# A change to a kernel

A Trainium2 kernel in raw Bass. Each change is traced through the code before it is run; then its result is given, and at the end why.

## The inputs

From the reference program:

~~~python
D_MODEL = 1024
BATCH = 1
SEQ = 512
DEPTH = 2
N_EVEN = (DEPTH + 1) // 2
N_ODD = DEPTH // 2
D_FF = 2816
RMS_EPS = 1e-6
ROPE_THETA = 10000.0
GLA_HEADS = 4
GLA_DK = 64
GLA_DV = 128
GLA_GATE_RANK = 16
GLA_GATE_TAU = 16.0
GLA_CHUNK = 64
POOL_WINDOWS = (2, 4, 8, 16)
POOL_GROUPS = 4
POOL_GROUP_DIM = 128
POOL_DIM = POOL_GROUPS * POOL_GROUP_DIM
ATT_HEADS = 8
ATT_KV_HEADS = 2
ATT_HEAD_DIM = 128
IDX_HEADS = 4
IDX_DIM = 64
TOPK_MAX = 256
Q_BLOCK = 128
EVEN_SIZES = (GLA_HEADS * GLA_DK, GLA_HEADS * GLA_DK, GLA_HEADS * GLA_DV, GLA_HEADS * GLA_DV, GLA_GATE_RANK, POOL_DIM)
EVEN_IN = sum(EVEN_SIZES)
EVEN_SPLITS = tuple(int(s) for s in np.cumsum(EVEN_SIZES)[:-1])
EVEN_MIX = GLA_HEADS * GLA_DV + POOL_DIM
ODD_SIZES = (ATT_HEADS * ATT_HEAD_DIM, ATT_KV_HEADS * ATT_HEAD_DIM, ATT_KV_HEADS * ATT_HEAD_DIM, IDX_HEADS * IDX_DIM, IDX_DIM, IDX_HEADS)
ODD_IN = sum(ODD_SIZES)
ODD_SPLITS = tuple(int(s) for s in np.cumsum(ODD_SIZES)[:-1])
CHUNK = 64
def setup_inputs(seed=0):
    out = dict(first_inputs(seed))
    for name, value in second_inputs(seed + 1).items():
        if name != "x":
            out[name + "_2"] = value
    return out
def setup_inputs(seed=0):
    import zlib
    import numpy as np
    out = dict(_drawn_inputs(seed))
    spreads = {}
    factors = {'ffn1_norm': 3.213,
     'ffn2_norm': 4.175,
     'gla_out_norm': 14.901,
     'pool_scale': 10.645,
     'final_norm': 2.782,
     'ada_b_2': 3.18,
     'a_norm_w_2': 3.113,
     'b_qn_w_2': 8.0,
     'b_kn_w_2': 8.0}
    for name, (base, spread) in spreads.items():
        noise = np.random.default_rng([zlib.crc32(name.encode()), seed]).standard_normal(out[name].shape)
        drawn = base * np.exp(spread * noise) if base else spread * noise
        out[name] = __import__('jax').numpy.asarray(drawn.astype(out[name].dtype))
    for name, factor in factors.items():
        out[name] = (out[name] * factor).astype(out[name].dtype)
    return out
~~~

## The kernel

This version passes the check below. Parts that the changes do not touch are left out, as marked.

~~~python
from contextlib import ExitStack
import concourse.bass as bass
from concourse import mybir
ALU = mybir.AluOpType
ACT = mybir.ActivationFunctionType
AX = mybir.AxisListType
F32 = mybir.dt.float32
F32R = mybir.dt.float32r
I32 = mybir.dt.int32
P = 128
T = 512
D = 1024
KT = D // P
TT = T // P
# ... lines 15 to 17 left out
NEG = -1.0e30
TAKEN = -3.0e38
# ... lines 20 to 26 left out
ATT_HEADS, ATT_KV, ATT_DH = 8, 2, 128
IDX_HEADS, IDX_DIM, TOPK = 4, 64, 128
# ... lines 29 to 33 left out
RAW, SPLIT, BANKS = 4, 4, 4
AHEAD = 3
# ... lines 36 to 38 left out
DSA_P = 16
# ... lines 40 to 60 left out
R_GLAN, R_POOLS, R_GATEB, R_GDNN, R_C, R_QN, R_KN, R_INV128, R_INV64 = 80, 84, 88, 90, 91, 99, 100, 101, 102
R_CONV, R_ADAB = P, 2 * P
class Steps:
    def __init__(self, sem, names, lead=0):
        self.sem, self.names, self.n, self.lead = sem, list(names), len(names), lead
        self.at = {name: k + 1 + lead for k, name in enumerate(self.names)}
        assert len(self.at) == self.n
        self.next = 0
    def done(self, name):
        assert self.names[self.next % self.n] == name, (name, self.names[self.next % self.n])
        self.next += 1
        return self.sem, 1
    def after(self, name, turn=0):
        return self.sem, turn * self.n + self.at[name]
    def turns_before(self, turn):
        return self.sem, turn * self.n + self.lead
def col(i, n=1, step=T):
    return bass.ds(i * step, n * step)
def first_and_second_block(nc, a, out):
    with ExitStack() as ctx:
        def sem(name):
            return ctx.enter_context(nc.semaphore(name))
        cursor = [16512]
        def sb(name, cols, dt=F32, parts=P):
# ... lines 85 to 88 left out
        x_hi, x_lo = sb("x_hi", KT * T, F32R), sb("x_lo", KT * T, F32R)
# ... lines 90 to 92 left out
        sumsq, rstd = sb("sumsq", T), sb("rstd", T)
        arena = cursor[0]
        cursor[0] += 48 * T * 4
        def tile(name, k, n=1, dt=F32):
            assert k + n <= 48
            return nc.alloc_sbuf_tensor_at(name, [P, n * T], dt, offset=arena + k * T * 4)
        h_hi, h_lo = tile("h_hi", 0, FT, F32R), tile("h_lo", FT, FT, F32R)
# ... lines 100 to 108 left out
        ident_r, ones_r, causal_r = sb("ident_r", P, F32R), sb("ones_r", P, F32R), sb("causal_r", P, F32R)
        fox_pick = sb("fox_pick", FOX_HEADS)
        ident, ones, ones64 = sb("ident", P), sb("ones", P), sb("ones64", P)
        swap128, swap64 = sb("swap128", P), sb("swap64", P)
        above_big, in_block, off_block = sb("above_big", P), sb("in_block", P), sb("off_block", P)
        par = sb("par", 3 * P)
# ... lines 115 to 123 left out
        std4, rs4 = (small[:, 56 + 8 * k:64 + 8 * k] for k in range(2))
# ... lines 125 to 127 left out
        sw = sb("sw", KT)
# ... lines 129 to 132 left out
        bank = [ctx.enter_context(nc.psum_tensor(f"bank{k}", [P, T], F32)) for k in range(8)]
# ... lines 134 to 137 left out
        block_done = sem("block_done")
        tile_free = sem("tile_free")
# ... lines 140 to 160 left out
        def load_raw(sp, raw, src, i=0, n=0, cols=(0, P), kts=KT):
# ... lines 162 to 164 left out
        def load(sp, b, src, i=0, n=0, cols=(0, P), kts=KT):
            load_raw(sp, raw_of(b), src, i, n, cols, kts)
# ... lines 167 to 178 left out
        def split_hi(act, b, i=0, n=0, raws=None):
            raw = raw_of(b)
            act.wait_ge(*loaded(raw, i, n if raws is None else raws))
            act.wait_ge(block_done, b + 1 + i * n)
            act.activation(w_hi[b % SPLIT][:], w_raw[raw % RAW][:], ACT.Copy).then_inc(w_hi_done, 1)
        def split_lo(dve, b, i=0, n=0):
            dve.wait_ge(w_hi_done, b + 1 + i * n)
            s = b % SPLIT
            dve.tensor_tensor(w_lo[s][:], w_raw[raw_of(b) % RAW][:], w_hi[s][:].bitcast(F32), ALU.subtract).then_inc(w_lo_done, 1)
        def products(pe, b, out, rhs_hi, rhs_lo, kts, first, last, i=0, n=0, part=None, parts=2, raws=None):
# ... lines 189 to 200 left out
        def x_of(buf):
            return lambda kt: buf[:, kt * T:kt * T + T]
        def weight_cols(w, i, k0=0, k1=KT):
            return w.rearrange("(k p) n -> p k n", p=P)[:, k0:k1, i]
# ... lines 205 to 214 left out
        def project_sp(sp, w, b0, count, col0):
            in_turns(sp, count, lambda u, i, n: load(sp, b0 + u, weight_cols(w, bass.ds(col0 + u * P + i * (n * P), P)), i, n))
        def project_act(act, b0, count):
            in_turns(act, count, lambda u, i, n: split_hi(act, b0 + u + AHEAD, i, n))
        def project_pe(pe, run, b0, t0, count, r=None):
# ... lines 220 to 240 left out
        def project_dve(dve, b0, t0, count, take):
            def one(u, i, n):
                split_lo(dve, b0 + u + AHEAD, i, n)
                dve.wait_ge(block_done, SPLIT + b0 + u + 1 + i * n)
                take(u + i * n, bank[(t0 + u) % BANKS][:]).then_inc(tile_free, 1)
            in_turns(dve, count, one)
# ... lines 247 to 273 left out
        def down_dve(dve, b0, t0, kts, scale, after=None):
# ... lines 275 to 371 left out
            def after(k):
                fold_hi(act, gain, k, ready, count0)
                square_act(act, r, k, ready, count0)
# ... lines 375 to 390 left out
        def folded_dve(dve, r):
            spread_dve(dve, r)
            dve.wait_ge(rstd_done, r + 1)
# ... lines 394 to 401 left out
            def low(k):
                dve.wait_ge(x_hi_done, KT * run + k + 1)
                hi = x_hi[:, k * T:k * T + T].bitcast(F32)
                dve.scalar_tensor_tensor(x_lo[:, k * T:k * T + T], xn[k % 2][:], shift[:, k:k + 1], hi,
                                         ALU.add, ALU.subtract).then_inc(x_ready, 1)
# ... lines 407 to 606 left out
        def gla_pe(pe, run, r):
# ... lines 608 to 647 left out
            for h in range(4):
# ... lines 649 to 651 left out
                for c in range(GLA_CH):
# ... lines 653 to 656 left out
                    if c:
                        mm = pe.matmul(bank[6 + h % 2][:, x], G.states[m][r, c * P:c * P + P], G.q[m][r, x], start=False, stop=c % 2 == 1)
# ... lines 659 to 776 left out
        def gla_pool(pool):
# ... lines 778 to 782 left out
            for g in range(POOL_GROUPS):
                pool.wait_ge(*gla_taken(13 + g))
                src = G.u[g]
                for d in range(g + 1):
                    w, dst = 2 ** d, G.win[d % 2]
# ... lines 788 to 790 left out
                    src = dst
# ... lines 792 to 800 left out
        nmax, rowsum, rinv = (small[:, 8 + 8 * k:16 + 8 * k] for k in range(3))
        def pipelined(units, first, second, third, between=None):
# ... lines 803 to 814 left out
        def ahead(units, first, second, between=None):
# ... lines 816 to 824 left out
        def att_names(units):
# ... lines 826 to 831 left out
        def att_pe(pe, S, turn, units, width, scores, values, p, pT, between=None, out_free=None):
# ... lines 833 to 836 left out
            def turned(u):
# ... lines 838 to 840 left out
                for j in range(width(u) // P):
                    mm = pe.transpose(bank[6][:, j * P:j * P + P], p[u % 2][:, j * P:j * P + P], ident[:])
                mm.then_inc(*S.pe.done(f"pt{u}"))
            def value(u):
                pe.wait_ge(*S.act.after(f"pc{u}", turn))
                if u == 0 and out_free:
                    pe.wait_ge(*out_free)
                out, n = values(u)
                for j in range(width(u) // P):
                    mm = pe.matmul(out, n(j), pT[u % 2][:, j * P:j * P + P], start=j == 0, stop=(j + 1) * P == width(u))
                mm.then_inc(*S.pe.done(f"pv{u}"))
            pipelined(units, score, turned, value, between)
        def att_dve(dve, S, turn, units, width, scale, between=None):
            def top(u):
                dve.wait_ge(*S.pe.after(f"s{u}", turn))
                dve.tensor_reduce(rowsum[:, u:u + 1], bank[4 + u % 2][:, 0:width(u)], AX.X, ALU.max).then_inc(*S.dve.done(f"mx{u}"))
                dve.wait_ge(*S.dve.after(f"mx{u}", turn))
                dve.tensor_scalar(nmax[:, u:u + 1], rowsum[:, u:u + 1], -scale, None, ALU.mult).then_inc(*S.dve.done(f"nm{u}"))
            def inverse(u):
                dve.wait_ge(*S.act.after(f"ex{u}", turn))
                dve.reciprocal(rinv[:, u:u + 1], rowsum[:, u:u + 1]).then_inc(*S.dve.done(f"ri{u}"))
            ahead(units, top, inverse, between)
        def att_act(act, S, turn, units, width, scale, p, pT, between=None):
            def exponentials(u):
                act.wait_ge(*S.dve.after(f"nm{u}", turn))
                act.activation(p[u % 2][:, 0:width(u)], bank[4 + u % 2][:, 0:width(u)], ACT.Exp, bias=nmax[:, u:u + 1],
                               scale=scale, accum_out=rowsum[:, u:u + 1]).then_inc(*S.act.done(f"ex{u}"))
            def copies(u):
                act.wait_ge(*S.pe.after(f"pt{u}", turn))
                if u >= 2:
                    act.wait_ge(*S.pe.after(f"pv{u - 2}", turn))
                act.activation(pT[u % 2][:, 0:width(u)], bank[6][:, 0:width(u)], ACT.Copy).then_inc(*S.act.done(f"pc{u}"))
            pipelined(units, exponentials, copies, None, between)
        def att_pool(pool, S, turn, units, width, p):
            for u in range(units):
                pool.wait_ge(*S.dve.after(f"ri{u}", turn))
# ... lines 877 to 974 stand in the diff
                    for g in range(2):
# ... lines 976 to 1038 stand in the diff
                dve.tensor_scalar(S.turns_[:], S.turns_[:], -ROUND, None, ALU.add).then_inc(*s.done(f"whole{m}"))
                dve.wait_ge(*s.after(f"whole{m}"))
                for k, c in enumerate((PI_A, PI_B, PI_C)):
# ... lines 1042 to 1065 stand in the diff
                        dve.wait_ge(*s.after(f"ac{t}{h - 1}"))
                        dve.scalar_tensor_tensor(S.work[t][:], r, w, S.work[t][:], ALU.mult, ALU.add).then_inc(*s.done(f"ac{t}{h}"))
                dve.wait_ge(*s.after(f"ac{t}{IDX_HEADS - 1}"))
                x = slice(t * P, t * P + P)
# ... lines 1070 to 1123 stand in the diff
        class Gdn:
            b0, t0 = BASE["gdn"]
            o = tile("gdn_o", 0, 16)
            qT, kT, k_tok, gates = tile("gdn_qT", 16), tile("gdn_kT", 17), tile("gdn_k_tok", 20), tile("gdn_gates", 21)
            zs = [tile(f"gdn_zs{h}", 18 + h) for h in range(2)]
            vb, kdec, qdec, attnT, E, Pw, W1, W2, W3, W4, W5 = (
                [tile(f"gdn_{n}{h}", 23 + 11 * h + k) for h in range(2)]
                for k, n in enumerate(("vb", "kdec", "qdec", "attnT", "E", "P", "W1_", "W2_", "W3_", "W4_", "W5_")))
            kbg = E
            vT = [tile(f"gdn_vT{h}", 45 + h) for h in range(2)]
            gsel = [sumsq, rstd]
            beta, g, kd, egl, bexp, negb, eg, diff = (gdn_cols[:, 64 * k:64 * k + 64] for k in range(8))
            conv_to = [qT, kT, vT[0], vT[1]]
            raw, x, ax, ex = W1[0], W2[0], W3[0], W4[0]
            reset, last_row = W5[0], W1[1]
            prep_pe = Steps(sem("gdn_prep_pe"), ["turn", "last"])
            prep_act = Steps(sem("gdn_prep_act"), ["beta", "x", "ax", "ex", "ln", "ea", "eg", "egl", "kd"])
            prep_dve = Steps(sem("gdn_prep_dve"), ["sp", "g", "cum", "last_row", "beta", "gt", "diff", "bexp", "negb"])
            prep_pool = Steps(sem("gdn_prep_pool"), ["gates", "ones", "reset"])
            end_act = Steps(sem("gdn_end_act"), [f"hi{k}" for k in range(16)])
            end_dve = Steps(sem("gdn_end_dve"), [f"lo{k}" for k in range(16)])
        class GdnNext:
            act = Steps(sem("gdn_next_act"), [f"cw{u}" for u in range(4)] + [f"cs{u}" for u in range(4)])
            dve = Steps(sem("gdn_next_dve"), [f"c{n}{u}" for u in range(4) for n in "ab"])
        GDN_QUARTERS = ["y1", "at", "y2", "y4", "p1", "p2", "p3", "q3", "g1", "g2", "v1", "f4", "v2", "tt", "wt", "vn0"]
        class GdnTurn:
            pe = Steps(sem("gdn_pe"), ["sum_q", "sum_k", "vt_0", "vt_1", "gb_0", "gb_1", "kt", "kk", "qk"]
                       + both(["y1", "at", "x2", "y2", "x4", "y4", "y8", "p1", "p2", "p3", "q3", "f", "g1", "f2", "g2", "v1", "f4", "v2", "tt", "wt"])
                       + [n for t in range(TT) for n in both([f"vn{t}"]) + [f"{n}{t}_{h}" for h in range(2) for n in (["o", "ds"] if t < TT - 1 else ["o"])]]
                       + both(["sum"]))
            act = Steps(sem("gdn_act"), ["sq_k", "sq_q", "sd_k", "sd_q", "eg_0", "eg_1", "kc"]
                        + both(["dec", "y1", "at", "y2", "y4", "y8", "q3", "g1", "g2", "f4", "tt", "wt"])
# ... lines 1156 to 1192 left out
        def gdn_pe(pe, run):
# ... lines 1194 to 1198 left out
            for t in range(TT):
                mm = pe.transpose(bank[6][:, t * 48:t * 48 + 48], G.gates[0:48, t * P:t * P + P], ident[0:48, 0:48])
# ... lines 1201 to 1204 left out
            def four(out, lhs, rhs, step):
                for t in range(TT):
                    x = slice(t * P, t * P + P)
                    mm = pe.matmul(out[:, x], lhs[:, x], rhs[:, x], start=True, stop=True)
                mm.then_inc(*H.pe.done(step))
            def turned(out, x, step):
                for t in range(TT):
                    c = slice(t * P, t * P + P)
                    mm = pe.transpose(out[:, c], x[:, c], ident[:])
                mm.then_inc(*H.pe.done(step))
            def project(m, u, i, part=None):
                if not part:
                    pe.wait_ge(tile_free, G.t0 + 1 + 6 * m + u + 1 + i * 12)
                products(pe, gdn_block(m, u), gdn_bank(m, u)[:], x_of(x_hi), x_of(x_lo), range(KT), True, True, i, 12, part, 4)
            for u in range(4):
                project(0, u, 0)
            def turn(j, i, m, last):
                act, dve, pool = ((lambda n, S=S: pe.wait_ge(*S.after(n, j))) for S in (H.act, H.dve, H.pool))
                def quarter(step):
                    if not last:
                        u, part = divmod(GDN_QUARTERS.index(step), 4)
# ... lines 1226 to 1323 left out
                for t in range(TT):
                    x = slice(t * P, t * P + P)
                    for h in range(2):
# ... lines 1327 to 1330 left out
                        mm = pe.matmul(vn, G.W4[h][:, x], G.vb[h][:, x], start=True, stop=t == 0)
                        if t:
                            mm = pe.matmul(vn, G.W2[h][:, x], S, start=False, stop=True)
# ... lines 1334 to 1468 left out
            dve.scalar_tensor_tensor(G.x[r, :], G.x[r, :], 0.0, G.ax[r, :], ALU.max, ALU.add).then_inc(*s.done("sp"))
# ... lines 1470 to 1509 left out
                def done(step):
                    return H.dve.done(step)
# ... lines 1512 to 1684 left out
        def fox_next_pe(pe, u, j, m, i):
            F, N = Fox, FoxNext
            def project(k, part=None):
                if not part:
                    pe.wait_ge(tile_free, F.t0 + 1 + 4 * m + k + 1 + i * 8)
                products(pe, fox_block(m, k), fox_bank(m, k)[:], x_of(x_hi), x_of(x_lo), range(KT), True, True, i, 8, part)
# ... lines 1691 to 1703 left out
        def fox_next_act(act, u, j, m, i):
            F, N = Fox, FoxNext
# ... lines 1706 to 1718 left out
        def fox_next_dve(dve, u, j, m, i):
            F, N = Fox, FoxNext
# ... lines 1721 to 1738 left out
        def fox_pe(pe, run):
            F, N, H = Fox, FoxNext, FoxTurn
# ... lines 1741 to 1752 left out
                def values(u):
                    h, t = divmod(u, TT)
                    return (bank[7][64 * h:64 * h + 64, t * P:t * P + P],
                            lambda k: F.v_tok[m][:, k * P + 64 * h:k * P + 64 * h + 64])
# ... lines 1757 to 1799 left out
            dve.tensor_copy(F.c_parts[64:P, :], F.cum[64:P, :]).then_inc(*s.done("high"))
# ... lines 1801 to 1814 left out
                dve.tensor_tensor(h_lo[:, col(j)], F.gated[:], h_hi[:, col(j)].bitcast(F32), ALU.subtract).then_inc(*H.dve.done("lo"))
            fox_turns(dve, turn)
            down_dve(dve, F.b0 + FOX_P, F.t0 + FOX_P, KT, mod[:, 5 * KT:6 * KT], after)
        def fox_pool(pool):
            F, H = Fox, FoxTurn
# ... lines 1820 to 1969 left out
            def after(k):
                act.wait_ge(tile_free, resid("fox") + k)
                x = slice(k * T, k * T + T)
                act.activation(y_T[:, x], hres[:, x], ACT.Copy, scale=gain[:, k:k + 1]).then_inc(out_normed, 1)
                square_act(act, r, k, tile_free, resid("fox"))
# ... lines 1975 to 2110 left out
~~~

## The check

Each version is built for the chip and then run in the instruction-level simulator with its race detector on. The run must end, and the outputs must be finite and agree with the reference within bounds. A version can fail by a data race, a semaphore race, a deadlock, NaN or inf, wrong values, a read of memory that it has not written, or a refusal by the build. The simulator fills memory that was never written with NaN and refuses most reads of bytes that still belong to an earlier tile.

## Change 1, to the kernel above

~~~diff
--- before.py
+++ after.py
@@ -877,98 +877,127 @@
                 x = p[u % 2][:, 0:width(u)]
                 pool.tensor_tensor(x, x, rinv[:, u:u + 1].to_broadcast([P, width(u)]), ALU.mult).then_inc(*S.pool.done(f"pn{u}"))
         dsa_qkv = tile("dsa_qkv", 30, 12)
+        DSA_UNITS, DSA_GROUP, DSA_LEAD = TT * ATT_HEADS, ATT_HEADS // ATT_KV, 3
+        DSA_BESIDE = [0, 0, 0, 0, 5, 10, 15, 19, 23, 27, 31, 34, 37]
+        dsa_late = ["k0", "k1"] + [f"q{h}" for h in range(ATT_HEADS)]
+        dsa_swaps = [[r for n, r in enumerate(dsa_late) if max(n + 1, 3) == d] for d in range(12)]
+        dsa_cols = tile("dsa_cols", 42)
+        DSA_ROUNDS = TOPK // 8
         class Dsa:
             b0, t0 = BASE["dsa"]
             kk, wi, qi = tile("dsa_kk", 8), tile("dsa_wi", 9), [tile(f"dsa_qi{m}", 10 + m) for m in range(2)]
-            qkv = dsa_qkv
-            k, v = ([dsa_qkv[:, n * T:n * T + T] for n in range(n0, n0 + 2)] for n0 in (8, 10))
+            q, k, v = ([dsa_qkv[:, n * T:n * T + T] for n in range(n0, n1)] for n0, n1 in ((2, 10), (0, 2), (10, 12)))
             cos, sin = [tile(f"dsa_cos{m}", 12 + m) for m in range(2)], [tile(f"dsa_sin{m}", 14 + m) for m in range(2)]
             bias = [tile(f"dsa_bias{t}", 16 + t, dt=F32R) for t in range(TT)]
             v_tok = tile("dsa_v_tok", 20, 2)
             work = [None, tile("dsa_work1", 42), tile("dsa_work2", 43), tile("dsa_work3", 46)]
-            relu = [tile(f"dsa_relu{m}", 44 + m) for m in range(2)]
-            part = [tile(f"dsa_part{m}", 47 - 4 * m) for m in range(2)]
-            part2 = [tile(f"dsa_part2{m}", 44 + m) for m in range(2)]
-            q_now = [tile(f"dsa_q_now{h}", 42 + 4 * h) for h in range(2)]
-            p, pT = [tile(f"dsa_p{m}", 8 + m) for m in range(2)], [tile(f"dsa_pT{m}", 10 + m) for m in range(2)]
+            relu = [tile(f"dsa_relu{m}", 20 + m) for m in range(2)]
+            part = [tile(f"dsa_part{m}", (47, 46)[m]) for m in range(2)]
+            part2 = [tile(f"dsa_part2{m}", (45, 21)[m]) for m in range(2)]
+            straight = [tile(f"dsa_straight{m}", (47, 44)[m]) for m in range(2)]
+            turned = [tile(f"dsa_turned{m}", (13, 15)[m]) for m in range(2)]
+            p, pT = [tile(f"dsa_p{m}", 8 + m) for m in range(4)], [tile("dsa_pT0", 45), sumsq]
+            nmax, negmax, rowsum, rinv = (dsa_cols[:, DSA_UNITS * k:DSA_UNITS * k + DSA_UNITS] for k in range(4))
             pos = nc.alloc_sbuf_tensor_at("dsa_pos", [P, T], I32, offset=arena + 42 * T * 4)
-            posf, ang, turns_ = tile("dsa_posf", 43), tile("dsa_ang", 44), tile("dsa_turns", 45)
+            posf, ang, turns_ = tile("dsa_posf", 43), tile("dsa_ang", 16), tile("dsa_turns", 17)
             wi_tok, top8 = small[:, 32:48], small[:, 48:56]
             ropes = ["kk", "qi0", "qi1"]
-            late = ["k0", "k1"] + [f"q{h}" for h in range(ATT_HEADS)]
-            rounds = TOPK // 8
+            late = dsa_late
             pos_loaded = sem("dsa_pos_loaded")
-            pe = Steps(sem("dsa_pe"), ["wt"] + [f"sw_{n}" for n in ropes] + [f"is{t}{h}" for t in range(1, TT) for h in range(IDX_HEADS)]
-                       + [f"sw_{r}" for r in late] + ["vt0", "vt1"])
-            act = Steps(sem("dsa_act"), [f"{n}{m}" for m in range(2) for n in ("sin", "abs", "cos")]
-                        + [f"rl{t}{h}" for t in range(1, TT) for h in range(IDX_HEADS)] + ["vt0", "vt1"])
-            dve = Steps(sem("dsa_dve"), ["posf"] + [f"{n}{m}" for m in range(2) for n in ("ang", "near", "whole", "r1", "r2", "r3", "r4")]
-                        + ["wt"] + [f"{n}_{r}" for r in ("kk", "qi0", "qi1") for n in ("sw", "add")]
+            pe = Steps(sem("dsa_pe"), ["sw_kk", "sw_qi0", "sw_qi1", "wt"]
+                       + [n for d in range(12) for n in [f"is{d + 1}{h}" for h in range(IDX_HEADS) if d < TT - 1]
+                          + [f"sw_{r}" for r in dsa_swaps[d]]] + ["vt0", "vt1"])
+            act = Steps(sem("dsa_act"), ["sin1", "abs1", "cos1", "sin0", "abs0", "cos0"]
+                        + [n for d in range(12) for n in [f"rl{d + 1}{h}" for h in range(IDX_HEADS) if d < TT - 1]
+                           + [f"sw_{r}" for r in dsa_swaps[d]]] + ["vt0", "vt1", "vt2", "vt3"])
+            dve = Steps(sem("dsa_dve"), ["posf"] + [f"{n}1" for n in ("ang", "near", "whole", "r1", "r2", "r3", "r4")] + ["sw_kk", "add_kk", "sw_qi0", "add_qi0", "sw_qi1", "add_qi1", "wt"]
+                        + [f"{n}0" for n in ("ang", "near", "whole", "r1", "r2", "r3", "r4")] + ["cos", "sin", "bias0"]
                         + [n for t in range(1, TT) for n in [f"ac{t}{h}" for h in range(IDX_HEADS)] + [f"diag{t}"] + [f"rest{t}"] * (t < TT - 1)]
-                        + [f"{n}{t}_{k}" for t in range(1, TT) for k in range(TOPK // 8) for n in ("top", "out")]
-                        + ["bias0", "bias1", "bias2", "bias3"] + [f"{n}_{r}" for r in late for n in ("sw", "add")])
-            pool = Steps(sem("dsa_pool"), [f"cos_{r}" for r in ropes + late])
-        class DsaPair:
-            n = att_names(2 * TT)
-            pe = Steps(sem("dsa_pair_pe"), n["pe"], len(n["pe"]))
-            act = Steps(sem("dsa_pair_act"), n["act"] + ["hi_0", "hi_1"])
-            dve = Steps(sem("dsa_pair_dve"), n["dve"] + ["lo_0", "lo_1"], 1)
-            pool = Steps(sem("dsa_pair_pool"), ["q_0", "q_1"] + n["pool"])
+                        + [n for t in range(1, TT) for n in [f"{n}{t}_{k}" for k in range(TOPK // 8) for n in ("top", "out")] + [f"bias{t}"]])
+            pool = Steps(sem("dsa_pool"), [f"cos_{r}" for r in ropes] + [f"{n}_{r}" for r in late for n in ("cos", "sin", "add")])
+        class DsaAtt:
+            units, groups = range(DSA_UNITS), range(DSA_UNITS // DSA_GROUP)
+            pe = Steps(sem("dsa_att_pe"), [f"s{u}" for u in range(DSA_LEAD)]
+                       + [n for u in units for n in [f"s{u + DSA_LEAD}"] * (u + DSA_LEAD < DSA_UNITS) + [f"pt{u}"] + [f"pv{u - 1}"] * (u > 0)]
+                       + [f"pv{DSA_UNITS - 1}"])
+            act = Steps(sem("dsa_att_act"), [f"ex{u}" for u in range(2)]
+                        + [n for u in units for n in [f"ex{u + 2}"] * (u + 2 < DSA_UNITS) + [f"pc{u}"]
+                           + [f"hi{u // DSA_GROUP - 1}"] * (u >= DSA_GROUP and u % DSA_GROUP == 1)] + [f"hi{DSA_UNITS // DSA_GROUP - 1}"])
+            dve = Steps(sem("dsa_att_dve"), [n for u in range(2) for n in (f"mx{u}", f"nm{u}")]
+                        + [n for u in units for n in [f"ri{u}"] + [f"mx{u + 2}", f"nm{u + 2}"] * (u + 2 < DSA_UNITS)
+                           + [f"lo{u // DSA_GROUP - 1}"] * (u >= DSA_GROUP and u % DSA_GROUP == 2)] + [f"lo{DSA_UNITS // DSA_GROUP - 1}"])
+            pool = Steps(sem("dsa_att_pool"), [f"pn{u}" for u in units])
         def dsa_taken(k):
             return tile_free, BANKS + Dsa.t0 + k + 1
-        def dsa_pairs(eng, body):
-            for g in range(ATT_KV):
-                with eng.Fori(0, ATT_HEADS // ATT_KV // 2) as i:
-                    body(i + g * (ATT_HEADS // ATT_KV // 2), g)
-        def dsa_keys(u):
-            return (u % TT + 1) * P
-        def dsa_out(h):
-            return bank[(7, 1)[h]]
+        def dsa_keys(t):
+            return (t + 1) * P
+        def dsa_unit(u):
+            t, h = divmod(u, ATT_HEADS)
+            return t, h, h // DSA_GROUP, dsa_keys(t)
         def dsa_sp(sp):
             b0, w = Dsa.b0, a["odd_w_in"][0]
             ki = weight_cols(w, slice(1792, 1856))
             load_pair(sp, b0, 0, ((ki, (0, 64)), (ki, (64, P))))
-            load(sp, b0 + 1, weight_cols(w, slice(1856, 1860)), cols=(0, 4))
             for m in range(2):
-                load(sp, b0 + 2 + m, weight_cols(w, slice(1536 + m * P, 1536 + m * P + P)))
-            project_sp(sp, w, b0 + 4, 12, 0)
+                load(sp, b0 + 1 + m, weight_cols(w, slice(1536 + m * P, 1536 + m * P + P)))
+            load(sp, b0 + 3, weight_cols(w, slice(1856, 1860)), cols=(0, 4))
+            for m in range(2):
+                load(sp, b0 + 4 + m, weight_cols(w, slice(1024 + m * P, 1024 + m * P + P)))
+            project_sp(sp, w, b0 + 6, 8, 0)
+            for m in range(2):
+                load(sp, b0 + 14 + m, weight_cols(w, slice(1280 + m * P, 1280 + m * P + P)))
             down_sp(sp, a["odd_w_out"][0], b0 + DSA_P, KT)
         def rope_tile(r):
-            if r[0] == "q" and r[1] != "i":
-                return dsa_qkv[:, int(r[1]) * T:int(r[1]) * T + T]
-            return {"kk": Dsa.kk, "qi0": Dsa.qi[0], "qi1": Dsa.qi[1], "k0": Dsa.k[0], "k1": Dsa.k[1]}[r]
+            if r in Dsa.late:
+                n = Dsa.late.index(r)
+                return dsa_qkv[:, n * T:n * T + T]
+            return {"kk": Dsa.kk, "qi0": Dsa.qi[0], "qi1": Dsa.qi[1]}[r]
         def rope_bank(r):
             return bank[{"kk": 4, "qi0": 5, "qi1": 6}[r]] if r in Dsa.ropes else bank[(4, 5)[Dsa.late.index(r) % 2]]
+        def dsa_out(k):
+            return bank[(6, 7)[k % 2]]
+        def by_heads(x, t, g):
+            return x[:, g * DSA_GROUP * T:(g + 1) * DSA_GROUP * T].rearrange("p (h t c) -> p h t c", h=DSA_GROUP, c=P)[:, :, t, :]
+        def heads3(x):
+            return x[:, :].rearrange("p (h c) -> p h c", c=P)
         def dsa_pe(pe, run, r):
-            S, H, s = Dsa, DsaPair, Dsa.pe
-            project_pe(pe, run, S.b0, S.t0, 4, r)
-            pe.wait_ge(*dsa_taken(1))
-            for t in range(TT):
-                mm = pe.transpose(bank[7][:, 4 * t:4 * t + 4], S.wi[0:4, t * P:t * P + P], ident[0:4, 0:4])
-            mm.then_inc(*s.done("wt"))
+            S, H, s = Dsa, DsaAtt, Dsa.pe
+            def project(u):
+                pe.wait_ge(tile_free, S.t0 + u + 1)
+                products(pe, S.b0 + u, bank[(S.t0 + u) % BANKS][:], x_of(x_hi), x_of(x_lo), range(KT), True, True)
             def swap(r):
                 if r in S.ropes:
-                    pe.wait_ge(*dsa_taken({"kk": 0, "qi0": 2, "qi1": 3}[r]))
+                    pe.wait_ge(*dsa_taken(S.ropes.index(r)))
+                    w = swap64
                 else:
-                    pe.wait_ge(*dsa_taken(13))
-                    k = S.late.index(r)
-                    if k >= 2:
-                        pe.wait_ge(*S.dve.after(f"sw_{S.late[k - 2]}"))
-                pe.matmul(rope_bank(r)[:], (swap64 if r in S.ropes else swap128)[:], rope_tile(r)[:], start=True, stop=True).then_inc(*s.done(f"sw_{r}"))
-            for r in S.ropes:
-                swap(r)
-            for t in range(1, TT):
-                for h in range(IDX_HEADS):
-                    x = slice(64 * (h % 2), 64 * (h % 2) + 64)
-                    if t == 1:
-                        pe.wait_ge(*S.dve.after("add_qi1"))
-                    else:
-                        pe.wait_ge(*S.act.after(f"rl{t - 1}{h}"))
-                    pe.matmul(bank[4 + h][:], S.qi[h // 2][x, t * P:t * P + P], S.kk[x, :], start=True, stop=True).then_inc(*s.done(f"is{t}{h}"))
-            project_pe(pe, run, S.b0 + 4, S.t0 + 4, 12)
-            pe.wait_ge(*S.act.after(f"rl3{IDX_HEADS - 1}"))
-            for r in S.late:
-                swap(r)
+                    n = S.late.index(r)
+                    pe.wait_ge(*dsa_taken(4 + n))
+                    pe.wait_ge(*(S.act.after(f"sw_{S.late[n - 2]}") if n >= 2 else S.act.after(f"rl3{IDX_HEADS - 1}")))
+                    w = swap128
+                pe.matmul(rope_bank(r)[:], w[:], rope_tile(r)[:], start=True, stop=True).then_inc(*s.done(f"sw_{r}"))
+            project_pe(pe, run, S.b0, S.t0, 3, r)
+            swap("kk")
+            project(3)
+            swap("qi0")
+            swap("qi1")
+            for d in range(12):
+                project(4 + d)
+                if d == 0:
+                    pe.wait_ge(*dsa_taken(3))
+                    for t in range(TT):
+                        mm = pe.transpose(bank[7][:, 4 * t:4 * t + 4], S.wi[0:4, t * P:t * P + P], ident[0:4, 0:4])
+                    mm.then_inc(*s.done("wt"))
+                    pe.wait_ge(*S.dve.after("add_qi1"))
+                    pe.wait_ge(*S.dve.after("wt"))
+                if d < TT - 1:
+                    t = d + 1
+                    for h in range(IDX_HEADS):
+                        x = slice(64 * (h % 2), 64 * (h % 2) + 64)
+                        if t > 1:
+                            pe.wait_ge(*S.act.after(f"rl{t - 1}{h}"))
+                        pe.matmul(bank[4 + h][:], S.qi[h // 2][x, t * P:t * P + P], S.kk[x, :], start=True, stop=True).then_inc(*s.done(f"is{t}{h}"))
+                for r in dsa_swaps[d]:
+                    swap(r)
             pe.wait_ge(*dsa_taken(15))
             for f in range(2):
                 for t in range(2):
@@ -976,63 +1005,115 @@
                         mm = pe.transpose(bank[6 + f][:, (2 * t + g) * P:(2 * t + g + 1) * P],
                                           S.v[g][:, (2 * f + t) * P:(2 * f + t + 1) * P], ident[:])
                 mm.then_inc(*s.done(f"vt{f}"))
-            pe.wait_ge(*S.dve.after(f"add_{S.late[-1]}"))
-            pe.wait_ge(*S.act.after("vt1"))
-            pe.sem_inc(H.pe.sem, H.pe.n)
-            def pair(j, g):
-                pe.wait_ge(*H.pool.after("q_0", j))
-                pe.wait_ge(*H.pool.after("q_1", j))
-                def scores(u, out):
-                    h, t = divmod(u, TT)
-                    pe.matmul(out, S.q_now[h][:, t * P:t * P + P], S.k[g][:, 0:dsa_keys(u)], start=True, stop=False)
-                    return pe.matmul(out, ident_r[:], S.bias[t][:, 0:dsa_keys(u)], start=False, stop=True)
-                def values(u):
-                    h, t = divmod(u, TT)
-                    return dsa_out(h)[:, t * P:t * P + P], lambda k: S.v_tok[:, (2 * k + g) * P:(2 * k + g + 1) * P]
-                att_pe(pe, H, j, 2 * TT, dsa_keys, scores, values, S.p, S.pT, None, H.dve.turns_before(j))
-            dsa_pairs(pe, pair)
-            down_pe(pe, S.b0 + DSA_P, S.t0 + DSA_P, KT, h_hi, h_lo, *H.dve.turns_before(ATT_HEADS // 2))
+            def scores(u):
+                t, h, g, keys = dsa_unit(u)
+                if u >= 4:
+                    pe.wait_ge(*H.act.after(f"ex{u - 4}"))
+                if t == 0:
+                    pe.wait_ge(*S.pool.after(f"add_q{h}"))
+                if h == 0:
+                    pe.wait_ge(*S.dve.after(f"bias{t}"))
+                out = bank[u % 4][:, 0:keys]
+                pe.matmul(out, S.q[h][:, t * P:t * P + P], S.k[g][:, 0:keys], start=True, stop=False)
+                pe.matmul(out, ident_r[:], S.bias[t][:, 0:keys], start=False, stop=True).then_inc(*H.pe.done(f"s{u}"))
+            def turned(u):
+                keys = dsa_unit(u)[3]
+                pe.wait_ge(*H.pool.after(f"pn{u}"))
+                pe.wait_ge(*(H.act.after(f"pc{u - 2}") if u >= 2 else S.act.after(f"sw_{S.late[u - 2]}")))
+                for k in range(keys // P):
+                    mm = pe.transpose(bank[4 + u % 2][:, k * P:k * P + P], S.p[u % 4][:, k * P:k * P + P], ident[:])
+                mm.then_inc(*H.pe.done(f"pt{u}"))
+            def values(u):
+                t, h, g, keys = dsa_unit(u)
+                n, i = divmod(u, DSA_GROUP)
+                pe.wait_ge(*H.act.after(f"pc{u}"))
+                if i == 0:
+                    pe.wait_ge(*(H.dve.after(f"lo{n - 2}") if n >= 2 else S.act.after("vt3")))
+                for k in range(keys // P):
+                    mm = pe.matmul(dsa_out(n)[:, i * P:i * P + P], S.v_tok[:, (2 * k + g) * P:(2 * k + g + 1) * P],
+                                   S.pT[u % 2][:, k * P:k * P + P], start=k == 0, stop=(k + 1) * P == keys)
+                mm.then_inc(*H.pe.done(f"pv{u}"))
+            for u in range(DSA_LEAD):
+                scores(u)
+            for u in H.units:
+                if u + DSA_LEAD < DSA_UNITS:
+                    scores(u + DSA_LEAD)
+                turned(u)
+                if u:
+                    values(u - 1)
+            values(DSA_UNITS - 1)
+            down_pe(pe, S.b0 + DSA_P, S.t0 + DSA_P, KT, h_hi, h_lo, *H.dve.after(f"lo{H.groups[-1]}"))
         def dsa_act(act, r, after):
-            S, H, s = Dsa, DsaPair, Dsa.act
+            S, H, s = Dsa, DsaAtt, Dsa.act
             act.dma_start(S.pos[:], a["positions"].to_broadcast([P, T])).then_inc(S.pos_loaded, 16)
             folded_act(act, r)
-            project_act(act, S.b0, 4)
-            for m in range(2):
+            def waves(m):
                 act.wait_ge(*S.dve.after(f"r4{m}"))
                 act.activation(S.sin[m][:], S.ang[:], ACT.Sin).then_inc(*s.done(f"sin{m}"))
                 act.activation(S.cos[m][:], S.ang[:], ACT.Abs).then_inc(*s.done(f"abs{m}"))
                 act.wait_ge(*s.after(f"abs{m}"))
                 act.activation(S.cos[m][:], S.cos[m][:], ACT.Sin, bias=half_pi, scale=-1.0).then_inc(*s.done(f"cos{m}"))
-            for t in range(1, TT):
-                for h in range(IDX_HEADS):
-                    act.wait_ge(*S.pe.after(f"is{t}{h}"))
-                    n = IDX_HEADS * (t - 1) + h
+            split_hi(act, S.b0 + AHEAD)
+            waves(1)
+            for u in range(1, 4):
+                split_hi(act, S.b0 + u + AHEAD)
+            waves(0)
+            act.wait_ge(*dsa_taken(3))
+            for d in range(12):
+                split_hi(act, S.b0 + 4 + d + AHEAD)
+                act.wait_ge(block_done, SPLIT + S.b0 + 4 + d + 1)
+                act.activation(dsa_qkv[:, d * T:d * T + T], bank[(S.t0 + 4 + d) % BANKS][:], ACT.Copy).then_inc(tile_free, 1)
+                if d < TT - 1:
+                    t = d + 1
+                    for h in range(IDX_HEADS):
+                        act.wait_ge(*S.pe.after(f"is{t}{h}"))
+                        n = IDX_HEADS * (t - 1) + h
+                        if n >= 2:
+                            tt, hh = divmod(n - 2, IDX_HEADS)
+                            act.wait_ge(*S.dve.after(f"ac{tt + 1}{hh}"))
+                        act.activation(S.relu[n % 2][:], bank[4 + h][:], ACT.Relu).then_inc(*s.done(f"rl{t}{h}"))
+                for r in dsa_swaps[d]:
+                    n = S.late.index(r)
+                    act.wait_ge(*S.pe.after(f"sw_{r}"))
                     if n >= 2:
-                        tt, hh = divmod(n - 2, IDX_HEADS)
-                        act.wait_ge(*S.dve.after(f"ac{tt + 1}{hh}"))
-                    act.activation(S.relu[n % 2][:], bank[4 + h][:], ACT.Relu).then_inc(*s.done(f"rl{t}{h}"))
-            project_act(act, S.b0 + 4, 12)
-            for f in range(2):
-                act.wait_ge(*S.pe.after(f"vt{f}"))
-                act.activation(S.v_tok[:, f * T:f * T + T], bank[6 + f][:], ACT.Copy).then_inc(*s.done(f"vt{f}"))
-            def pair(j, g):
-                att_act(act, H, j, 2 * TT, dsa_keys, ATT_DH ** -0.5, S.p, S.pT)
-                for h in range(2):
-                    act.wait_ge(*H.pe.after(f"pv{TT * h + TT - 1}", j))
-                    act.activation(h_hi[:, col(j * 2 + h)], dsa_out(h)[:], ACT.Copy).then_inc(*H.act.done(f"hi_{h}"))
-            dsa_pairs(act, pair)
+                        act.wait_ge(*S.pool.after(f"add_{S.late[n - 2]}"))
+                    act.activation(S.turned[n % 2][:], rope_bank(r)[:], ACT.Copy).then_inc(*s.done(f"sw_{r}"))
+            act.wait_ge(*S.dve.after(f"ac3{IDX_HEADS - 1}"))
+            for t in range(TT):
+                f = t // 2
+                if t % 2 == 0:
+                    act.wait_ge(*S.pe.after(f"vt{f}"))
+                act.activation(S.v_tok[:, 2 * t * P:2 * t * P + 2 * P], bank[6 + f][:, (t % 2) * 2 * P:(t % 2) * 2 * P + 2 * P],
+                               ACT.Copy, scale=rs4[:, t:t + 1]).then_inc(*s.done(f"vt{t}"))
+            def exponentials(u):
+                keys = dsa_unit(u)[3]
+                act.wait_ge(*H.dve.after(f"nm{u}"))
+                act.activation(S.p[u % 4][:, 0:keys], bank[u % 4][:, 0:keys], ACT.Exp, bias=S.negmax[:, u:u + 1], scale=ATT_DH ** -0.5,
+                               accum_out=S.rowsum[:, u:u + 1]).then_inc(*H.act.done(f"ex{u}"))
+            def high(n):
+                t, _, g, _ = dsa_unit(n * DSA_GROUP)
+                act.wait_ge(*H.pe.after(f"pv{n * DSA_GROUP + DSA_GROUP - 1}"))
+                act.activation(by_heads(h_hi, t, g), heads3(dsa_out(n)), ACT.Copy).then_inc(*H.act.done(f"hi{n}"))
+            for u in range(2):
+                exponentials(u)
+            for u in H.units:
+                if u + 2 < DSA_UNITS:
+                    exponentials(u + 2)
+                keys = dsa_unit(u)[3]
+                act.wait_ge(*H.pe.after(f"pt{u}"))
+                if u >= 2:
+                    act.wait_ge(*H.pe.after(f"pv{u - 2}"))
+                act.activation(S.pT[u % 2][:, 0:keys], bank[4 + u % 2][:, 0:keys], ACT.Copy).then_inc(*H.act.done(f"pc{u}"))
+                if u >= DSA_GROUP and u % DSA_GROUP == 1:
+                    high(u // DSA_GROUP - 1)
+            high(H.groups[-1])
             down_act(act, S.b0 + DSA_P, KT, after)
         def dsa_dve(dve, r, after):
-            S, H, s = Dsa, DsaPair, Dsa.dve
-            folded_dve(dve, r)
-            project_dve(dve, S.b0, S.t0, 4, lambda k, src: dve.tensor_tensor([S.kk, S.wi, S.qi[0], S.qi[1]][k][:], src, rstd[:], ALU.mult))
-            dve.wait_ge(S.pos_loaded, 16)
-            dve.tensor_copy(S.posf[:], S.pos[:]).then_inc(*s.done("posf"))
-            dve.wait_ge(*s.after("posf"))
-            for m, row in enumerate((R_INV128, R_INV64)):
-                if m:
-                    dve.wait_ge(*S.act.after("abs0"))
-                dve.tensor_scalar(S.ang[:], S.posf[:], par[:, row:row + 1], None, ALU.mult).then_inc(*s.done(f"ang{m}"))
+            S, H, s = Dsa, DsaAtt, Dsa.dve
+            def angles(m):
+                if m == 0:
+                    dve.wait_ge(*S.act.after("cos1"))
+                dve.tensor_scalar(S.ang[:], S.posf[:], par[:, (R_INV128, R_INV64)[m]:(R_INV128, R_INV64)[m] + 1], None, ALU.mult).then_inc(*s.done(f"ang{m}"))
                 dve.wait_ge(*s.after(f"ang{m}"))
                 dve.tensor_scalar(S.turns_[:], S.ang[:], 1.0 / TWO_PI, ROUND, ALU.mult, ALU.add).then_inc(*s.done(f"near{m}"))
                 dve.wait_ge(*s.after(f"near{m}"))
@@ -1042,24 +1123,42 @@
                     dve.scalar_tensor_tensor(S.ang[:], S.turns_[:], -c, S.ang[:], ALU.mult, ALU.add).then_inc(*s.done(f"r{k + 1}{m}"))
                     dve.wait_ge(*s.after(f"r{k + 1}{m}"))
                 dve.tensor_scalar(S.ang[:], S.ang[:], 3.1415925, -3.1415925, ALU.min, ALU.max).then_inc(*s.done(f"r4{m}"))
-            dve.wait_ge(*S.pe.after("wt"))
-            dve.tensor_scalar(S.wi_tok, bank[7][:, 0:16], IDX_DIM ** -0.5 * IDX_HEADS ** -0.5, None, ALU.mult).then_inc(*s.done("wt"))
-            def rotate(r, m):
-                order = S.ropes + S.late
-                n = order.index(r)
+            def taken(u, dst):
+                split_lo(dve, S.b0 + u + AHEAD)
+                dve.wait_ge(block_done, SPLIT + S.b0 + u + 1)
+                dve.tensor_tensor(dst[:], bank[(S.t0 + u) % BANKS][:], rstd[:], ALU.mult).then_inc(tile_free, 1)
+            def rotate(r):
+                n = S.ropes.index(r)
                 dve.wait_ge(*S.pe.after(f"sw_{r}"))
                 dve.wait_ge(*S.pool.after(f"cos_{r}"))
                 if n >= 2:
-                    dve.wait_ge(*s.after(f"add_{order[n - 2]}"))
-                dve.tensor_tensor(S.part2[n % 2][:], rope_bank(r)[:], S.sin[m][:], ALU.mult).then_inc(*s.done(f"sw_{r}"))
+                    dve.wait_ge(*s.after(f"add_{S.ropes[n - 2]}"))
+                dve.tensor_tensor(S.part2[n % 2][:], rope_bank(r)[:], S.sin[1][:], ALU.mult).then_inc(*s.done(f"sw_{r}"))
                 dve.wait_ge(*s.after(f"sw_{r}"))
                 dve.tensor_tensor(rope_tile(r)[:], S.part[n % 2][:], S.part2[n % 2][:], ALU.add).then_inc(*s.done(f"add_{r}"))
-            for r in S.ropes:
-                rotate(r, 1)
-            for t in range(1, TT):
+            dve.wait_ge(S.pos_loaded, 16)
+            dve.tensor_copy(S.posf[:], S.pos[:]).then_inc(*s.done("posf"))
+            dve.wait_ge(*s.after("posf"))
+            angles(1)
+            folded_dve(dve, r)
+            for u, dst in enumerate((S.kk, S.qi[0], S.qi[1])):
+                taken(u, dst)
+            rotate("kk")
+            taken(3, S.wi)
+            rotate("qi0")
+            rotate("qi1")
+            dve.wait_ge(*S.pe.after("wt"))
+            dve.tensor_scalar(S.wi_tok, bank[7][:, 0:16], IDX_DIM ** -0.5 * IDX_HEADS ** -0.5, None, ALU.mult).then_inc(*s.done("wt"))
+            angles(0)
+            split_lo(dve, S.b0 + 4 + AHEAD)
+            for n, x in (("cos", S.cos[0]), ("sin", S.sin[0])):
+                dve.wait_ge(*S.act.after(f"{n}0"))
+                dve.tensor_tensor(x[:], x[:], rstd[:], ALU.mult).then_inc(*s.done(n))
+            dve.tensor_copy(S.bias[0][:, 0:P], causal_r[:].bitcast(F32)).then_inc(*s.done("bias0"))
+            def index_scores(t):
                 for h in range(IDX_HEADS):
                     dve.wait_ge(*S.act.after(f"rl{t}{h}"))
-                    r, w = S.relu[h % 2][:], S.wi_tok[:, 4 * t + h:4 * t + h + 1]
+                    r, w = S.relu[(IDX_HEADS * (t - 1) + h) % 2][:], S.wi_tok[:, 4 * t + h:4 * t + h + 1]
                     if h == 0:
                         dve.tensor_scalar(S.work[t][:], r, w, None, ALU.mult).then_inc(*s.done(f"ac{t}{h}"))
                     else:
@@ -1070,54 +1169,72 @@
                 dve.tensor_tensor(S.work[t][:, x], S.work[t][:, x], causal_r[:].bitcast(F32), ALU.add).then_inc(*s.done(f"diag{t}"))
                 if t < TT - 1:
                     dve.memset(S.work[t][:, (t + 1) * P:T], NEG).then_inc(*s.done(f"rest{t}"))
-            dve.wait_ge(*s.after("diag3"))
-            for u in range(12):
-                split_lo(dve, S.b0 + 4 + u + AHEAD)
-                dve.wait_ge(block_done, SPLIT + S.b0 + 4 + u + 1)
-                dve.tensor_tensor(S.qkv[:, u * T:u * T + T], bank[(S.t0 + 4 + u) % BANKS][:], rstd[:], ALU.mult).then_inc(tile_free, 1)
-                t = 1 + u // 4
+            def select(n):
+                t, k = n // DSA_ROUNDS + 1, n % DSA_ROUNDS
                 w = S.work[t][:, 0:dsa_keys(t)]
-                for k in range(4 * (u % 4), 4 * (u % 4) + 4):
-                    if k or t > 1:
-                        dve.wait_ge(*s.after(f"out{t}_{k - 1}" if k else f"out{t - 1}_{S.rounds - 1}"))
-                    dve.max(S.top8, w).then_inc(*s.done(f"top{t}_{k}"))
-                    dve.wait_ge(*s.after(f"top{t}_{k}"))
-                    dve.match_replace(w, S.top8, w, TAKEN).then_inc(*s.done(f"out{t}_{k}"))
-            dve.wait_ge(*s.after(f"out3_{S.rounds - 1}"))
-            dve.tensor_copy(S.bias[0][:, 0:P], causal_r[:].bitcast(F32)).then_inc(*s.done("bias0"))
-            for t in range(1, TT):
-                w = slice(0, dsa_keys(t))
-                dve.tensor_scalar(S.bias[t][:, w], S.work[t][:, w], TAKEN / 2, NEG, ALU.is_gt, ALU.mult).then_inc(*s.done(f"bias{t}"))
-            for r in S.late:
-                rotate(r, 0)
-            dve.sem_inc(H.dve.sem, 1)
-            def pair(j, g):
-                att_dve(dve, H, j, 2 * TT, dsa_keys, ATT_DH ** -0.5)
-                for h in range(2):
-                    x = col(j * 2 + h)
-                    dve.wait_ge(*H.act.after(f"hi_{h}", j))
-                    dve.tensor_tensor(h_lo[:, x], dsa_out(h)[:], h_hi[:, x].bitcast(F32), ALU.subtract).then_inc(*H.dve.done(f"lo_{h}"))
-            dsa_pairs(dve, pair)
+                if k:
+                    dve.wait_ge(*s.after(f"out{t}_{k - 1}"))
+                else:
+                    dve.wait_ge(*s.after(f"bias{t - 1}" if t > 1 else "diag1"))
+                dve.max(S.top8, w).then_inc(*s.done(f"top{t}_{k}"))
+                dve.wait_ge(*s.after(f"top{t}_{k}"))
+                dve.match_replace(w, S.top8, w, TAKEN).then_inc(*s.done(f"out{t}_{k}"))
+                if k == DSA_ROUNDS - 1:
+                    dve.wait_ge(*s.after(f"out{t}_{k}"))
+                    dve.tensor_scalar(S.bias[t][:, 0:dsa_keys(t)], w, TAKEN / 2, NEG, ALU.is_gt, ALU.mult).then_inc(*s.done(f"bias{t}"))
+            for d in range(12):
+                if d:
+                    split_lo(dve, S.b0 + 4 + d + AHEAD)
+                if d < TT - 1:
+                    index_scores(d + 1)
+                for n in range(DSA_BESIDE[d], DSA_BESIDE[d + 1]):
+                    select(n)
+            def top(u):
+                if DSA_BESIDE[12] + u < 3 * DSA_ROUNDS:
+                    select(DSA_BESIDE[12] + u)
+                keys = dsa_unit(u)[3]
+                dve.wait_ge(*H.pe.after(f"s{u}"))
+                dve.tensor_reduce(S.nmax[:, u:u + 1], bank[u % 4][:, 0:keys], AX.X, ALU.max).then_inc(*H.dve.done(f"mx{u}"))
+                dve.wait_ge(*H.dve.after(f"mx{u}"))
+                dve.tensor_scalar(S.negmax[:, u:u + 1], S.nmax[:, u:u + 1], -ATT_DH ** -0.5, None, ALU.mult).then_inc(*H.dve.done(f"nm{u}"))
+            def low(n):
+                t, _, g, _ = dsa_unit(n * DSA_GROUP)
+                dve.wait_ge(*H.act.after(f"hi{n}"))
+                dve.tensor_tensor(by_heads(h_lo, t, g), heads3(dsa_out(n)), by_heads(h_hi, t, g).bitcast(F32), ALU.subtract).then_inc(*H.dve.done(f"lo{n}"))
+            assert 3 * DSA_ROUNDS <= DSA_BESIDE[12] + 2 * ATT_HEADS
+            for u in range(2):
+                top(u)
+            for u in H.units:
+                dve.wait_ge(*H.act.after(f"ex{u}"))
+                dve.reciprocal(S.rinv[:, u:u + 1], S.rowsum[:, u:u + 1]).then_inc(*H.dve.done(f"ri{u}"))
+                if u + 2 < DSA_UNITS:
+                    top(u + 2)
+                if u >= DSA_GROUP and u % DSA_GROUP == 2:
+                    low(u // DSA_GROUP - 1)
+            low(H.groups[-1])
             down_dve(dve, S.b0 + DSA_P, S.t0 + DSA_P, KT, 1.0, after)
         def dsa_pool(pool):
-            S, H, s = Dsa, DsaPair, Dsa.pool
-            pool.wait_ge(*dsa_taken(3))
+            S, H, s = Dsa, DsaAtt, Dsa.pool
             pool.wait_ge(*S.act.after("cos1"))
-            order = S.ropes + S.late
-            for n, r in enumerate(order):
-                if r == "k0":
-                    pool.wait_ge(*dsa_taken(13))
-                    pool.wait_ge(*S.dve.after("bias3"))
+            for n, r in enumerate(S.ropes):
+                pool.wait_ge(*dsa_taken(n))
                 if n >= 2:
-                    pool.wait_ge(*S.dve.after(f"add_{order[n - 2]}"))
-                pool.tensor_tensor(S.part[n % 2][:], rope_tile(r)[:], S.cos[r in S.ropes][:], ALU.mult).then_inc(*s.done(f"cos_{r}"))
-            pool.wait_ge(*S.dve.after(f"add_{S.late[-1]}"))
-            def pair(j, g):
-                for h in range(2):
-                    pool.wait_ge(H.pe.sem, j * H.pe.n + H.pe.at[f"s{TT * h + TT - 1}"] - H.pe.n)
-                    pool.tensor_copy(S.q_now[h][:], S.qkv[:, col(j * 2 + h)]).then_inc(*H.pool.done(f"q_{h}"))
-                att_pool(pool, H, j, 2 * TT, dsa_keys, S.p)
-            dsa_pairs(pool, pair)
+                    pool.wait_ge(*S.dve.after(f"add_{S.ropes[n - 2]}"))
+                pool.tensor_tensor(S.part[n % 2][:], rope_tile(r)[:], S.cos[1][:], ALU.mult).then_inc(*s.done(f"cos_{r}"))
+            pool.wait_ge(*S.dve.after("add_qi1"))
+            pool.wait_ge(*S.dve.after("sin"))
+            for n, r in enumerate(S.late):
+                x, y = S.straight[n % 2], S.turned[n % 2]
+                pool.wait_ge(*dsa_taken(4 + n))
+                pool.tensor_tensor(x[:], rope_tile(r)[:], S.cos[0][:], ALU.mult).then_inc(*s.done(f"cos_{r}"))
+                pool.wait_ge(*S.act.after(f"sw_{r}"))
+                pool.tensor_tensor(y[:], y[:], S.sin[0][:], ALU.mult).then_inc(*s.done(f"sin_{r}"))
+                pool.wait_ge(*s.after(f"sin_{r}"))
+                pool.tensor_tensor(rope_tile(r)[:], x[:], y[:], ALU.add).then_inc(*s.done(f"add_{r}"))
+            for u in H.units:
+                x = S.p[u % 4][:, 0:dsa_unit(u)[3]]
+                pool.wait_ge(*H.dve.after(f"ri{u}"))
+                pool.tensor_tensor(x, x, S.rinv[:, u:u + 1].to_broadcast([P, dsa_unit(u)[3]]), ALU.mult).then_inc(*H.pool.done(f"pn{u}"))
         gdn_cols = tile("gdn_cols", 22)
         def both(names):
             return [f"{n}_{h}" for n in names for h in range(2)]
~~~

### Trace

1. The hunks in order.
 - Classes: `Dsa` buffers move (`relu` to slots 20-21, `part` 47/46, `part2` 45/21, `straight` 47/44, `turned` 13/15, `p` 8-11, `pT` 45 and `sumsq`, `ang`/`turns_` 16/17, `dsa_cols` on 42). `DsaPair` with its `Fori` becomes the unrolled `DsaAtt` of 32 units.
 - `dsa_sp`: wi becomes block 3, and k comes before q and v.
 - `dsa_pe`: swaps and index scores sit beside projections; scores use banks 0-3, transposes 4-5, values 6-7.
 - `dsa_act`: takes late projections from PSUM and increments `tile_free`; v is scaled by `rs4`.
 - `dsa_dve`: `angles(1)` precedes `folded_dve`; top-k is spread out; cos/sin are multiplied by `rstd`.
 - `dsa_pool`: does the late rotation; `q_now` goes.

2. Block numbering. SP loads b0 = ki pair, b0+1..2 = qi, b0+3 = wi, b0+4..5 = k (columns 1024), b0+6..13 = q, b0+14..15 = v (1280). `dsa_qkv` index d then holds k at 0-1, q at 2-9, v at 10-11. `q, k, v = ... ((2, 10), (0, 2), (10, 12))` and `late` agree. DVE takes `(S.kk, S.qi[0], S.qi[1])` as u = 0..2, then wi as 3. Splits cover b0+3..b0+18 on ACT (1+3+12) and on DVE (4+1+11), which matches 16 blocks at `AHEAD` 3.

3. Does `tile_free`, now incremented by two engines, race? DVE makes four increments; ACT runs `act.wait_ge(*dsa_taken(3))` before its first of twelve. The next DVE increment is in `down_dve`, after waits on scores that PE issues after `dsa_taken(15)`. The total stays 16. PE's `tile_free, S.t0 + u + 1` equals `dsa_taken(u-4)`, so the bank's previous tile has left.

4. Early part: is there a cycle? ACT does split b0+3, then `waves(1)`, which needs r41. DVE produces that from the position DMA before `folded_dve`, with no ACT step but that DMA. `waves(0)` needs r40, behind `rotate("qi1")` and `wt`. PE reaches `wt` after `project(4)`, needing split b0+4 (ACT u=1, DVE `taken(1)`) and `dsa_taken(0)`, all earlier. ACT then passes, and split b0+7 feeds DVE's `split_lo(dve, S.b0 + 4 + AHEAD)`. At d=1 and d=2 PE uses splits b0+5 and b0+6, already made. The scores `is2h` wait for `rl1h`, which ACT issues at d=0. No cycle.

5. Early slots. DVE writes `ang` (16), `turns_` (17) and `posf` (43) before the fold. A preceding feed-forward keeps h in 0-43, but DVE's last take there waits for PE's last product. Where `xn` lies is left out. `bias0` overwrites slot 16 after `wait_ge(cos0)`, which covers `sin0` and `abs0`. `angles(0)` waits for `cos1` before overwriting `ang`.

6. Shared slots later.
 - `part2[1]` and `relu[1]` share 21: ACT's first ReLU follows `is10`, which waits `add_qi1`.
 - `v_tok` over `relu`: ACT waits `ac33`.
 - `turned` over `cos[1]`/`sin[1]`: its first write follows `sw_k0`, behind `rl33`, hence behind `add_qi1`.
 - `straight[0]` over `part[0]`: Pool waits `add_qi1`.
 - `work3` over `part[1]`: its reader `add_qi0` is earlier on DVE, which waits on its own later steps (`ang0` and on) before `ac30`.
 - `dsa_cols` over `work1`: `bias1` comes at select n=15; `top(0)` begins at n=37, after `select(16)` waited for `bias1`. ACT's `rowsum` write follows `nm0`.
 - `p` 8-11 over kk/wi/qi: `ex0` follows `s0`, issued after the last PE use.

7. Swaps: `max(n + 1, 3)` gives d=3: k0, k1, q0; d=4: q1; up to d=10: q7. PE's q0 swap waits ACT's `sw_k0`. ACT's copy of q0 waits Pool's `add_k0`, which needs `sw_k0` and DVE's `sin`; both come earlier. Pool overwrites `rope_tile(r)` only after ACT's copy, hence after PE read the raw tile. The `sin_` to `add_` dependence on Pool has its own wait. Banks 4 and 5 are released by `rl33`, then by each `sw_` copy. Pool's operands are all SBUF, legal for GPSIMD.

8. Values: multiplying cos/sin by `rstd` distributes over x·cos + swap(x)·sin, with a factor per token column, so the rotation is unchanged. v is transposed raw, and `scale=rs4[:, t:t+1]` multiplies each token partition. Columns `(t % 2) * 2 * P` of bank 6+f match the transposes `(2 * t + g) * P`. Is `rs4` written here? Its writer is left out. The names `std4`/`rs4` and `spread_dve` suggest per-token deviations and their inverses, one column per token tile, spread into `rstd`. This is the open point.

9. Step order. DVE: `posf`, angles 1, kk, qi0, qi1, `wt`, angles 0, `cos`, `sin`, `bias0`, three index groups (d=0..2), then selects from d=3 (n 0-4). This agrees with the list. Selects n=37..47 fall in `top(0)`..`top(10)`; `bias3` is complete well before unit 24 needs it. `DsaAtt` lists match: hi0..hi6 at u=5..29, lo0..lo6 at u=6..30, then hi7 and lo7. Class-body comprehensions take class names only as outermost iterables.

10. Attention pipeline. First trips: PE s0-s2, s3, pt0, s4 (ex0), pt1, pv0. ACT: ex0, ex1, ex2, pc0, ex3, pc1. DVE: top0, top1, ri0, top2. Every wait points backward. Middle, u=8: PE issues s11 after ex7, which ACT made at u=5; pt8 waits pn8 and pc6. pv8 starts n=2 and waits lo0, issued by DVE at u=6 after hi0 (ACT u=5, needing pv3). Last: pv31, hi7, lo7, then down waits lo7. No deadlock.

11. Reuse. Bank u%4 is rewritten after `ex{u-4}`, itself after `nm`, so DVE and ACT are both through. Banks 4/5 wait `pc{u-2}`, or the final `sw_` copies q6 (bank 4) and q7 (bank 5). Banks 6/7 first wait `vt3`, then lo(n-2), and hi/lo of a bank are serial. `p[u%4]` is rewritten by ex(u) after ACT has waited pt(u-3). `pT` waits pv(u-2). Each value group opens with start over 128 columns while earlier groups in its bank are complete; the Trainium skill says a first matmul clears bank bits but not data, so those results stay. `pT[1]` on `sumsq`: the next squares follow hi7 on ACT, after pv31.

12. Operands: `by_heads` gives [128, 4, 128] against the bank's [128, 4, 128]. DVE's subtraction has one PSUM input. `h_lo` uses slots 22-29, clear of `dsa_qkv` at 30.

13. Weighing: no printed line gives a fault. Riskiest is ACT's new read of `rs4`, with its writer out of sight; its timing is ordered by the `ac3` wait if DVE writes it in the fold. The count of 3 given to `project_pe` with `r` is also unseen. The riskiest fully visible access, `turned` over `cos[1]`/`sin[1]`, is closed by PE's wait on `add_qi1`. The forecast is a pass.

Verdict before the run: it passes the check (chance of passing: 80 in 100).

### Result

The version passed the check. It also gave the right result on a Trainium2 chip.

## Why change 1 passed

A near version deadlocked:

~~~text
DeadlockException: Deadlock detected!
simulate(): machine quiescent with 36 timeline(s) still parked — deadlock:
  core 0 I-12516: parked on SemWait { wait: SyncWait { sync_type: semaphore, id: 158, ant_name: Some("dsa_act"), wait_mode: sem_ge_imm, wait_value: Some(7), wait_reg: None }, receive_overhead_ns: 29 }
  core 0 I-18089: parked on SemWait { wait: SyncWait { sync_type: semaphore, id: 106, ant_name: Some("w_lo_done"), wait_mode: sem_ge_reg, wait_value: None, wait_reg: Some("SP_tmp_925") }, receive_overhead_ns: 0 }
[cut]
~~~

From that version to this one:

~~~diff
--- before.py
+++ after.py
@@ -1150,6 +1150,6 @@
             dve.wait_ge(*S.pe.after("wt"))
             dve.tensor_scalar(S.wi_tok, bank[7][:, 0:16], IDX_DIM ** -0.5 * IDX_HEADS ** -0.5, None, ALU.mult).then_inc(*s.done("wt"))
+            angles(0)
             split_lo(dve, S.b0 + 4 + AHEAD)
-            angles(0)
             for n, x in (("cos", S.cos[0]), ("sin", S.sin[0])):
                 dve.wait_ge(*S.act.after(f"{n}0"))
~~~

The order on the Vector queue is where it could most easily have broken. ACT runs `waves(0)`, whose first line waits for `r40`, and only afterwards, in the d = 0 trip, `split_hi(act, S.b0 + 4 + d + AHEAD)`: block b0+7. On the Vector engine `split_lo(dve, S.b0 + 4 + AHEAD)` waits for `w_hi_done` of that block. `angles(0)` stands before it and produces `r40`, so ACT passes and then makes the high part.

The near version had these two lines swapped. The Vector queue then waited for ACT's split of b0+7 while ACT waited for `r40`, which stood behind that wait: a two-engine cycle on every schedule.

The message fits. `dsa_act` counts `sin1, abs1, cos1, sin0, abs0, cos0` as 1 to 6, so value 7 is `rl10`. The waiter is likely PE, which at d = 1 waits for `rl10` before `is20`. The park on `w_lo_done` is likely SP, waiting to reload a raw slot. The uncut part does not print the Vector–ACT pair.

The rule comes from the code, with the message's deadlock confirming it: each engine takes its waits in order, so a producer behind a wait for a signal that its consumer makes only after waiting for that product never runs.

The trace in hindsight. The forecast was right. Step 4 decided it: `r40` comes first, "ACT then passes", and only then does split b0+7 feed `split_lo`. Step 13 ranked another access as riskiest.



Steps 5, 8 and 13 rested partly on left-out lines: where `xn` lies, who writes `rs4`, and `project_pe` with a count of 3. The pass in the simulator and the right result on the chip settle that `rs4` held usable values and that the count worked for this run. They show no harm from slots 16, 17 and 43 but do not print where `xn` lies.

To carry over. When a change interleaves two engines' work that was done in separate phases, list each engine's waits in order, and check that every value the other engine needs before its next signal is produced ahead of the wait on that signal.
